# A change to a kernel

A Trainium2 kernel in Tile. Each change is traced through the code before it is run; then its result is given, and at the end why.

## The inputs

From the reference program:

~~~python
D_MODEL = 1024
BATCH = 1
SEQ = 256
DEPTH = 1
N_MIXERS = 4
EPS = 1e-6
CONV_WIDTH = 31
HGRN_EXPAND = 128
HGRN_HEADS = D_MODEL // HGRN_EXPAND
HGRN_CHUNK = 64
POOL_WINDOWS = (2, 4, 8, 16)
POOL_GROUPS = len(POOL_WINDOWS)
POOL_DIM = D_MODEL // POOL_GROUPS
SB_HEADS = 16
SB_HEAD_DIM = D_MODEL // SB_HEADS
SB_BLOCK = 128
MOE_GROUPS = 4
MOE_EXPERTS_PER_GROUP = 8
MOE_EXPERTS = MOE_GROUPS * MOE_EXPERTS_PER_GROUP
MOE_TOP_K = 2
MOE_HIDDEN = D_MODEL // 2
MOE_BLOCK = 128
DEPTH_2 = 2
N_A = DEPTH_2 // 2
N_B = DEPTH_2 - N_A
H_A = 16
NOPE_A = 64
ROPE_A = 32
V_A = 64
Q_LORA = 768
KV_LORA = 256
WIDTH_A = H_A * V_A
QBLOCK = 128
H_B = 16
HD_B = 64
WIDTH_B = H_B * HD_B
MOBA_BLOCK = 256
MOBA_TOPK = 3
QCHUNK = 8
THETA = 10000.0
LN_EPS = 1e-5
RMS_EPS = 1e-6
ALPHA = (2 * DEPTH_2) ** 0.25
BETA = (8 * DEPTH_2) ** (-0.25)
_drawn_inputs = setup_inputs
def setup_inputs(seed=0):
    out = dict(first_inputs(seed))
    for name, value in second_inputs(seed + 1).items():
        if name != "x":
            out[name + "_2"] = value
    return out
def setup_inputs(seed=0):
    import zlib
    import numpy as np
    out = dict(_drawn_inputs(seed))
    spreads = {}
    factors = {'ada_b': 3.007,
     'norm_mix_g': 5.403,
     'conv_b_in': 8.0,
     'conv_b_dw': 7.356,
     'conv_ln_g': 4.909,
     'conv_ln_b': 6.692,
     'moe_b_rg': 8.0,
     'moe_b_re': 8.0,
     'mla_q_norm_2': 8.0,
     'mla_kv_norm_2': 8.0}
    for name, (base, spread) in spreads.items():
        noise = np.random.default_rng([zlib.crc32(name.encode()), seed]).standard_normal(out[name].shape)
        drawn = base * np.exp(spread * noise) if base else spread * noise
        out[name] = __import__('jax').numpy.asarray(drawn.astype(out[name].dtype))
    for name, factor in factors.items():
        out[name] = (out[name] * factor).astype(out[name].dtype)
    return out
~~~

## The kernel

This version passes the check below. Parts that the changes do not touch are left out, as marked.

~~~python
from contextlib import ExitStack
import concourse.bass as bass
import concourse.tile as tile
from concourse import mybir
F32 = mybir.dt.float32
F32R = mybir.dt.float32r
I32 = mybir.dt.int32
AF = mybir.ActivationFunctionType
OP = mybir.AluOpType
AX = mybir.AxisListType
P = 128
T = 256
NT = 2
D = 1024
KD = 8
E = 32
NS = E - 1
FIXED = 4
FH = 512
CAP = 64
TAPS = 31
PADL = 31
UW = PADL + T
VW = 284
EPS = 1e-6
NH = 16
QL = 768
KVL = 256
RD = 32
ALPHA = 4.0 ** 0.25
LN_EPS = 1e-5
BIG = 1.0e30
V_C, V_AB, V_MIX, V_FFN, V_BIN, V_BDW, V_LNG, V_LNB, V_QN, V_KN, V_FIN = 0, 8, 56, 64, 72, 88, 96, 104, 112, 118, 120
V_ROWS = 128
W_LG, W_LB = 0, 8
# ... lines 36 to 38 left out
CONV_PE = (4, 5, 6, 7)
VV_N = (1, 2)
VV_ACT = [(n, b) for n in VV_N for b in range(4)]
WSP = 4
HALVED = (3,)
ADA_AT = (2, 3)
CONV = ((0,), (4,), (1,), (5,), (6,), (2, 3), (7,))
PRE = 1
LAST_CUT = 4
RING_A = 3
RING_B = 3
RING_D_AT = (1, 2)
RING_D = 2
OVF_AT = 20
TC_ACT = (1,3,5,7)
SPLIT_AHEAD = 2
TC_FIRST = 3
TC_TAGS = ("pt", "pt", "sc2", "sc3")
KR_ACT = 1
KN_ACT = (1, 3)
ROT_Q = ("pj","sc3")
ROT_KV = ("pj", "sc0", "sc3", "sc1")
ROT_Q0 = ("pj", "pj")
ROT_OUT = ("pj", "pj", "sc0", "sc1")
ROT_B = ("pj", "pj", "sc0", "sc1")
QC_ACT = (0,1)
SPLIT_FIRST = 2
SPLIT_EARLY = 2
GATE_A = ()
GATE_B = (0, 1)
OUT_A = 4, 1
OUT_B = 4, 2
WARM = 3
SPLIT_WAIT = 2
FIN_ACT = ((0, 1), (1, 0))
CQ_FIRST = 2
def pieces():
    out = []
    def add(shape, *key):
        out.append((key, shape))
    def add_ada(v):
        for h in range(2):
            add((KD, 512), "ada", v * D + h * 512)
# ... lines 82 to 92 left out
    def add_moe(e, part):
        add(((KD, FH), (KD, FH), (4, D))[part], "moe", e, part)
# ... lines 95 to 117 left out
PIECES, WO_AT, MOE_FROM, MOE_TO = pieces()
class Weights:
    def __init__(self, nc, pools, ahead):
        self.nc, self.pools, self.ahead = nc, pools, ahead
        self.src, self.tiles, self.nload, self.nget, self.cap = [], [], 0, 0, 1 << 30
        self.named, self.cuts = {}, {}
    def add(self, ap, shape, pool=None):
        if pool is None:
            pool = self.pools.pop(0)
            self.pools.append(pool)
        self.src.append((ap, shape, pool))
    def fill(self, upto):
        while self.nload < min(upto, self.cap, len(self.src)):
            ap, shape, pool = self.src[self.nload]
            if callable(ap):
                ap = ap()
            n = 1
            for s in shape:
                n *= s
            t = self.named.get(pool, pool).tile([P, 4096], F32, name="w", tag="w")
            v = t[:, :n]
            if len(shape) == 2:
                v = v.rearrange("p (a b) -> p a b", a=shape[0])
            elif len(shape) == 3:
                v = v.rearrange("p (a b c) -> p a b c", a=shape[0], b=shape[1])
            h = n // self.cuts.get(self.nload, 1)
            for i in range(0, n, h):
                self.nc.sync.dma_start(t[:, i:i + h], ap[:, i:i + h])
            self.tiles.append(v)
            self.nload += 1
    def peek(self, n):
        self.fill(self.nget + n + 1)
        return self.tiles[self.nget + n]
    def get(self):
        i = self.nget
        self.fill(i + 1 + self.ahead)
        self.nget += 1
        t = self.tiles[i]
        self.tiles[i] = None
        return t
def build(tc, A, out, dbg=None, stop=None):
# ... lines 159 to 161 left out
    PSUM = bass.MemoryType.PSUM
    def dump(name, t):
        if name in dbg:
            nc.sync.dma_start(dbg[name], t)
    def mm(o, l, r, start, stop):
        ins = nc.tensor.matmul(o, l, r, start=start, stop=stop)
        if pe_order:
            tc.keep_in_program_order(ins)
        return ins
    def tr(o, i):
        ins = nc.tensor.transpose(o, i, ident)
        if pe_order:
            tc.keep_in_program_order(ins)
    pe_order = []
    const = ctx.enter_context(tc.tile_pool(name="const", bufs=1))
    ring_a = ctx.enter_context(tc.tile_pool(name="ring_a", bufs=RING_A))
    ctxR, ctxE = ExitStack(), ExitStack()
    ring_b = ctxR.enter_context(tc.tile_pool(name="ring_b", bufs=RING_B))
# ... lines 180 to 187 left out
    W = Weights(nc, order, 2 * (RING_A + RING_B))
    slot_expert = {}
    def expert_weights(i, n):
        if i not in slot_expert:
            slot_expert.clear()
            slot_expert[i] = nc.values_load(eidx[0:1, i:i + 1], engines=[mybir.EngineType.SP], min_val=i, max_val=i + 1,
                                            skip_runtime_bounds_check_because="an index and a comparison's result")
        return A["moe"][bass.ds(slot_expert[i], 1), n].rearrange("o p n -> p (o n)")
    flat, at = A["wst"], 0
# ... lines 197 to 215 left out
    rt = ctxR.enter_context(tc.tile_pool(name="rt", bufs=1))
    ctxH = ExitStack()
    hx = ctxH.enter_context(tc.tile_pool(name="hx", bufs=1, side="right"))
    pre = ctxB.enter_context(tc.tile_pool(name="pre", bufs=1))
    cst = const.tile([P, C_SEL], F32, name="cst")
    cstp = pre.tile([P, C_N - C_SEL], F32, name="cstp")
    vec = pre.tile([P, V_ROWS], F32, name="vec")
    vecl = const.tile([P, V_ROWS - V_QN], F32, name="vecl")
    x2 = pre.tile([P, NT, D], F32, name="x2")
    vraw = pre.tile([P, P], F32, name="vraw")
# ... lines 226 to 233 left out
    ones = pre.tile([P, P], F32, name="ones")
    nc.vector.memset(ones, 1.0)
    mean1 = pre.tile([P, P], F32, name="mean1")
    nc.vector.memset(mean1, 1.0 / D)
    crep = pre.tile([P, KD, 32], F32, name="crep")
    nident = pre.tile([P, P], F32R, name="nident")
    nc.vector.tensor_scalar(nident, ident, -1.0, None, op0=OP.mult)
    modc = const.tile([P, 48], F32, name="modc")
    zeros = pre.tile([P, 74], F32, name="zeros")
    nc.vector.memset(zeros, 0.0)
    aff = const.tile([P, 2, KD], F32, name="aff")
    small = const.tile([P, 16], F32, name="small")
    expn = const.tile([P, 8], F32, name="expn")
    nc.gpsimd.memset(expn, -0.5)
    def rsqrt(dst, ss, scale, eps):
        n = dst.shape[-1]
        nc.vector.tensor_scalar(dst, ss, scale, eps, op0=OP.mult, op1=OP.add)
        return nc.gpsimd.tensor_tensor(out=dst, in0=dst, in1=expn[:, :n], op=OP.pow)
    def split(hi, lo, src, eng=None):
        a = nc.scalar.copy(hi, src)
        return a, (eng or nc.vector).tensor_sub(lo, src, hi.bitcast(F32))
    def scaled_split(hi, lo, src, g):
        a = nc.scalar.activation(hi, src, AF.Identity, scale=g)
        return a, nc.vector.scalar_tensor_tensor(lo, src, g, hi.bitcast(F32), op0=OP.mult, op1=OP.subtract)
    def ada_steps(pt, w, ks, bias=None):
        for k in ks:
            j = k % 4
            if k >= 4 and bias is not None:
                r = V_AB + bias + j
                mm(pt[32 * j:32 * j + 32, P * j:P * j + P], ident[:, r:r + 1].to_broadcast([P, 32]), vraw, False, False)
            mm(pt[32 * j:32 * j + 32, :], crep[:, k, :], w[:, k, :], k < 4, k >= 4)
    def ada_sums(psp, w, bias=None):
        pt = psp.tile([P, 512], F32, name="adp", tag="adp")
        ada_steps(pt, w, range(KD), bias)
        return pt
    def ada_part(psp, pool, ps=None, bias=None):
        pt = ada_sums(psp, W.get(), bias)
        if ps is None:
            ps = pool.tile([P, 512], F32, name="ads", tag="ads")
        nc.scalar.copy(ps, pt)
        return ps
    def ada_cols(v, psp, pool):
        for h in range(2):
            ps = ada_part(psp, pool)
            pc = psp.tile([P, 4, 4, 32], F32, name="adc", tag="adc")
            for q in range(4):
                nc.tensor.transpose(pc[:, q].rearrange("p j r -> p (j r)"), ps[:, P * q:P * q + P], ident)
            c = slice(8 * v + 4 * h, 8 * v + 4 * h + 4)
            nc.vector.reduce_sum(modc[:, c], pc[:, :, :, 0], axis=AX.X)
            nc.vector.tensor_add(modc[:, c], modc[:, c], vec[:, V_AB + 8 * v + 4 * h:V_AB + 8 * v + 4 * h + 4])
    wk = ctxB.enter_context(tc.tile_pool(name="wk", bufs=2))
    ctxP = ExitStack()
    xy = ctxP.enter_context(tc.tile_pool(name="xy", bufs=1))
    ctxV = ExitStack()
    cv = ctxV.enter_context(tc.tile_pool(name="cv", bufs=1))
    ctxS = ExitStack()
    wsp = ctxS.enter_context(tc.tile_pool(name="wsp", bufs=WSP))
    psA = ctxB.enter_context(tc.tile_pool(name="psA", bufs=1, space=PSUM))
    psU = ctxB.enter_context(tc.tile_pool(name="psU", bufs=2, space=PSUM))
    wr = pre.tile([P, KD, 36], F32, name="wr")
    br = pre.tile([P, 36], F32, name="br")
    wdw = pre.tile([P, KD, TAPS], F32, name="wdw")
    pv = psU.tile([P, P], F32, name="pv", tag="tp")
# ... lines 297 to 307 left out
    sq = xy.tile([P, D], F32, name="sq", tag="up")
    st = pre.tile([P, 8], F32, name="st")
# ... lines 310 to 312 left out
    xn = xy.tile([P, NT, D], F32, name="xn", tag="y")
    for t in range(NT):
        nc.vector.tensor_scalar(xn[:, t, :], x2[:, t, :], st[:, 2 + t:3 + t], None, op0=OP.mult)
    def transpose_k(src, k):
        pt = psU.tile([P, T], F32, name="pt", tag="tp")
        for t in range(NT):
            nc.tensor.transpose(pt[:, P * t:P * t + P], src[:, t, P * k:P * k + P], ident)
        return pt
    ada_cols(1, psA, wk)
    xT = xy.tile([P, KD, T], F32, name="xT", tag="up")
# ... lines 323 to 328 left out
    def halves(w, c0):
        ws = []
        for i in range(2):
            wh = wsp.tile([P, 4, P], F32R, name="wh", tag="wh")
            wl = wsp.tile([P, 4, P], F32R, name="wl", tag="wl")
            split(wh, wl, w[:, 4 * i:4 * i + 4, c0:c0 + P])
            ws.append((wh, wl))
        return ws
    first = halves(W.peek(2), 0)
    ada_cols(0, psA, wk)
    hh = hx.tile([P, KD, T], F32R, name="hh")
    hl = hx.tile([P, KD, T], F32R, name="hl")
# ... lines 341 to 345 left out
    y = xy.tile([P, KD, T], F32, name="y", tag="y")
    def uproj(w, c0, ws=None):
        ws = ws or halves(w, c0)
        pu = psU.tile([P, T], F32, name="pu", tag="pu")
        n = 0
        for k in range(KD):
            wh, wl = ws[k // 4]
            for l, r in ((wh, hh), (wh, hl), (wl, hh)):
                mm(pu, l[:, k % 4, :], r[:, k, :], n == 0, n == 23)
                n += 1
        return pu
    def conv_taps(ms):
        for k in range(TAPS):
            for m in ms:
                u = up[:, m, k + 1:k + 1 + T]
                if k == 0:
                    nc.vector.tensor_scalar(y[:, m, :], u, wdw[:, m, 0:1], vec[:, V_BDW + m:V_BDW + m + 1],
                                            op0=OP.mult, op1=OP.add)
                else:
                    nc.vector.scalar_tensor_tensor(y[:, m, :], u, wdw[:, m, k:k + 1], y[:, m, :],
                                                   op0=OP.mult, op1=OP.add)
    def conv_pe(m, n):
        py = psU.tile([P, T], F32, name="py", tag="pu")
        cvp = (cv, cv2)[n % 2]
        vs = []
        wb = cvp.tile([P, 4, 8, 32], F32, name="wb")
        nc.scalar.dma_start(wb.rearrange("p b g c -> p (b g c)"), A["wbd"][n])
        for b in range(4):
            vv = cvp.tile([P, VW], F32, name="vv", tag=f"vv{b}")
# ... lines 375 to 377 left out
            else:
                pvv = psU.tile([P, VW], F32, name="pvv", tag="tp")
# ... lines 380 to 388 left out
    for q in range(4):
        w = W.get()
        for i in range(2):
# ... lines 392 to 394 left out
            if up is None:
                up = xy.tile([P, KD, UW], F32, name="up", tag="up")
                nc.gpsimd.memset(up[:, :, 0:PADL], 0.0)
            sg = wk.tile([P, T], F32, name="sg", tag="sg")
# ... lines 399 to 405 left out
    cv2 = ctxV.enter_context(tc.tile_pool(name="cv2", bufs=1))
    ring_c = ctxE.enter_context(tc.tile_pool(name="ring_c", bufs=1, side="right"))
# ... lines 408 to 410 left out
    mp = wk.tile([P, T], F32, name="mp", tag="mp", bufs=1)
    CONV_ORDER = [k for g in CONV for k in g]
    asum = wk.tile([P, T], F32, name="asum", tag="asum", bufs=1)
    def running_sum(i, acc, new, first):
        if i == first + 1:
            nc.gpsimd.tensor_add(acc, y[:, CONV_ORDER[first], :], new)
        elif i > first:
            nc.gpsimd.tensor_add(acc, acc, new)
    def products(col, src, stop):
        for t in range(NT):
            mm(pst[:, col + t:col + t + 1], src[:, P * t:P * t + P], mean1[:, 0:1], False, stop and t == NT - 1)
    def chunk_stats(i, k):
        sub = nc.vector.tensor_sub(y[:, k, :], y[:, k, :], mp)
        s2 = wk.tile([P, T], F32, name="s2", tag="sg" if i < 6 else "ads")
# ... lines 425 to 439 left out
    g2b = rt.tile([P, D], F32, name="g2b")
    def ada_at(i):
# ... lines 442 to 445 left out
        if i == ADA_AT[1]:
            ada_cols(3, psA, wk)
            sw = pre.tile([P, KD, 36], F32, name="sw")
            s36 = pre.tile([P, 36], F32, name="s36")
            nc.vector.tensor_tensor(out=sw, in0=wr, in1=modc[:, 24:32].unsqueeze(2).to_broadcast([P, KD, 36]), op=OP.mult)
            nc.vector.reduce_sum(s36, sw.rearrange("p k n -> p n k"), axis=AX.X)
            pc36 = psA.tile([P, 36], F32, name="pc36", tag="adc")
# ... lines 453 to 456 left out
    for group in CONV:
# ... lines 458 to 461 left out
        for k in group:
            if i == PRE - 1:
                pmp = psA.tile([P, T], F32, name="pmp", tag="pmu")
# ... lines 465 to 467 left out
                pms = psA.tile([P, T], F32, name="pms", tag="pmu")
                pst = psA.tile([P, 4], F32, name="pst", tag="adr")
# ... lines 470 to 472 left out
            elif i >= PRE:
                if i == KD - 1:
                    pe_order.append(1)
                chunk_stats(i, k)
            ada_at(i)
# ... lines 478 to 481 left out
    wsp = ctxP.enter_context(tc.tile_pool(name="wsp", bufs=WSP))
    xt = ctxP.enter_context(tc.tile_pool(name="xt", bufs=1))
    g1b = xt.tile([P, D], F32, name="g1b")
    nc.scalar.dma_start(g1b, A["vecs"][V_AB + 16:V_AB + 24, :].rearrange("r c -> (r c)").unsqueeze(0).to_broadcast([P, D]))
    def rows_of(w, k, in_order=False):
        wh = wsp.tile([P, 512], F32R, name="wh", tag="wh")
        wl = wsp.tile([P, 512], F32R, name="wl", tag="wl")
        for a in split(wh, wl, w[:, k, :]):
            if in_order:
                keep(a)
        return wh, wl
    keep = tc.keep_in_program_order
    wo = W.peek(wo_at - W.nget)
    wos = [rows_of(wo, k, True) for k in range(2)]
    def centre(*ks):
        for k in ks:
            keep(nc.vector.tensor_sub(y[:, k, :], y[:, k, :], pms))
    ga = [W.get(), W.get()]
    pga = [psA.tile([P, 512], F32, name="adp", tag=tag) for tag in ("adp", "adc")]
    gate1 = [wk.tile([P, 512], F32, name="ads", tag="ads") for h in range(2)]
    ada_steps(pga[0], ga[0], range(0, 6))
    keep(nc.vector.tensor_copy(st[:, 0:4], pst))
    keep(nc.vector.tensor_mul(st[:, 2:4], st[:, 2:4], st[:, 2:4]))
    keep(nc.vector.scalar_tensor_tensor(st[:, 0:2], st[:, 0:2], EPS, st[:, 2:4], op0=OP.add, op1=OP.subtract))
    nc.gpsimd.tensor_tensor(out=st[:, 0:2], in0=st[:, 0:2], in1=expn[:, 0:2], op=OP.pow)
    keep(nc.scalar.activation(small[:, 8:9], small[:, 0:1], AF.Silu))
    centre(0, 1)
    wos.append(rows_of(wo, 2, True))
    rst = wk.tile([P, T], F32, name="rst", tag="mp", bufs=1)
    for t in range(NT):
        keep(nc.vector.tensor_scalar(rst[:, P * t:P * t + P], ident, st[:, t:t + 1], None, op0=OP.mult))
    prs = psA.tile([P, T], F32, name="prs", tag="adr")
    mm(prs, ones, rst, True, True)
    ada_steps(pga[0], ga[0], range(6, 8))
    ada_steps(pga[1], ga[1], range(KD))
    wos.append(rows_of(wo, 3, True))
    del wo
    yh = xy.tile([P, KD, T], F32R, name="yh", tag="up")
    yl = xt.tile([P, KD, T], F32R, name="yl")
    yss = []
    for k in range(KD + 1):
        if k < KD:
            keep(nc.vector.tensor_mul(y[:, k, :], y[:, k, :], prs))
            yss.append(wk.tile([P, T], F32, name="ysl", tag="ht"))
            keep(nc.scalar.activation(yss[k], y[:, k, :], AF.Silu, scale=vec[:, V_LNG + k:V_LNG + k + 1],
                                      bias=vec[:, V_LNB + k:V_LNB + k + 1]))
            keep(nc.scalar.copy(yh[:, k, :], yss[k]))
            if k < 2:
                keep(nc.scalar.copy(gate1[k], pga[k]))
        if k:
            keep(nc.vector.tensor_sub(yl[:, k - 1, :], yss[k - 1], yh[:, k - 1, :].bitcast(F32)))
        if k + 2 < KD:
            centre(k + 2)
    del yss, ga, pga
    x2T = y
    pl = psA.tile([P, 72], F32, name="pl", tag="pmu")
    mm(pl, ones, zeros[:, 0:72], True, False)
    ss = pre.tile([P, 2, NT], F32, name="ss")
    def wout(po, t, k, wh, wl):
        c = slice(P * t, P * t + P)
        mm(po, yh[:, k, c], wh, k == 0, False)
        mm(po, yl[:, k, c], wh, False, False)
        mm(po, yh[:, k, c], wl, False, k == KD - 1)
    def residual(h, t, po, cut):
        n = 512 // cut
        for i in range(cut):
            c = slice(512 * h + n * i, 512 * h + n * i + n)
            r = wk.tile([P, n], F32, name="rg", tag="ads")
            nc.vector.tensor_mul(r, po[:, n * i:n * i + n], g1b[:, c])
            nc.vector.tensor_add(x2[:, t, c], x2[:, t, c], r)
        r = wk.tile([P, 512], F32, name="rq", tag="rq", bufs=1)
        nc.scalar.activation(r, x2[:, t, 512 * h:512 * h + 512], AF.Square, accum_out=ss[:, h, t:t + 1])
    pts = {}
    def turn(k, ts=(0, 1)):
        if k not in pts:
            pts[k] = psU.tile([P, T], F32, name="pt", tag="tp")
        for t in ts:
            tr(pts[k][:, P * t:P * t + P], x2[:, t, P * k:P * k + P])
        if ts[-1] == NT - 1:
            (nc.vector.tensor_copy if k % 2 else nc.scalar.copy)(x2T[:, k, :], pts.pop(k))
    def router(k):
        for t in range(NT):
            mm(pl[:, 36 * t:36 * t + 36], x2T[:, k, P * t:P * t + P], wr[:, k, :], False, k == KD - 1 and t == NT - 1)
    po = [psU.tile([P, 512], F32, name="po", tag="pu") for t in range(NT)]
    w = W.get()
    for k in range(KD):
        ws = wos[k] if k < WSP else rows_of(w, k)
        for t in range(NT):
            wout(po[t], t, k, *ws)
        if k in (3, 5):
            h = k // 2 - 1
            c = slice(512 * h, 512 * h + 512)
            pr = psA.tile([P, 512], F32, name="adw", tag="adc")
            mm(pr, sel, gate1.pop(0), True, True)
            nc.vector.tensor_add(g1b[:, c], pr, g1b[:, c])
            del pr
        if k == 4:
            ada_part(psA, wk, g2b[:, 0:512], 40)
    del wos, ws
    ada_part(psA, wk, g2b[:, 512:], 44)
    for t in range(NT):
        residual(0, t, po[t], 1)
    w = W.get()
    po = [psA.tile([P, 512], F32, name="po", tag="adr"), psU.tile([P, 512], F32, name="po", tag="pu")]
    for k in range(KD - 2):
        ws = rows_of(w, k)
        for t in range(NT):
            wout(po[t], t, k, *ws)
        del ws
        for i in range(2):
            if k >= KD - 4:
                router(2 * (k - KD + 4) + i)
        for i in range(2):
            if KD - 5 <= k < KD - 3:
                turn(2 * (k - KD + 5) + i)
    ws = [rows_of(w, k) for k in (KD - 2, KD - 1)]
    del w
    for t in range(NT):
        for i in range(2):
            wout(po[t], t, KD - 2 + i, *ws[i])
        residual(1, t, po[t], 1 + t)
    del ws, po
    def gate2(h):
        pr = psA.tile([P, 512], F32, name="adr", tag="adc")
        mm(pr, sel, g2b[:, 512 * h:512 * h + 512], True, True)
        return pr
    pr = gate2(0)
    nc.scalar.copy(g2b[:, 0:512], pr)
    for t in range(NT):
        for k in (4, 5):
# ... lines 612 to 617 left out
    dump("x2", x2)
    del yh, yl, y, x2T
    ctxP.close()
    xs = ctxE.enter_context(tc.tile_pool(name="xs", bufs=1, side="right"))
    ring_d = ctxE.enter_context(tc.tile_pool(name="ring_d", bufs=RING_D, side="right"))
# ... lines 623 to 626 left out
    rsqrt(st[:, 6:8], st[:, 4:6], 1.0 / D, EPS)
    nc.scalar.activation(expn[:, 4:5], st[:, 6:7], AF.Exp, scale=0.0)
    rs2 = rt.tile([P, NT], F32, name="rs2")
    nc.vector.tensor_copy(rs2, st[:, 6:8])
    xh2 = xs.tile([P, NT, D], F32R, name="xh2")
    xl2 = xs.tile([P, NT, D], F32R, name="xl2")
    dr = wk.tile([P, NT, P], F32, name="dr", tag="mp", bufs=1)
# ... lines 634 to 638 left out
    for t in range(NT):
        for j in range(2):
            pws.append(psA.tile([P, 512], F32, name="pw", tag=("adr", "adp")[j]) if t else
                       psU.tile([P, 512], F32, name="pw", tag="pu"))
# ... lines 643 to 645 left out
    def rest_of_rows(t):
        for j in range(2):
            keep(nc.scalar.copy(xl2[:, t, 512 * j:512 * j + 512], pws[2 * t + j]))
    lg = pre.tile([P, NT, 36], F32, name="lg")
# ... lines 650 to 652 left out
    posp = rt.tile([P, NT, E], F32, name="posp")
    turns = rt.tile([P, 2, E], F32, name="turns")
    eidx = rt.tile([1, E], I32, name="eidx")
    G = rt.tile([P, NT, E], F32, name="G")
    r1 = rt.tile([P, NT, 16], F32, name="r1")
# ... lines 658 to 660 left out
    g4 = rt.tile(B4, F32, name="g4")
    eq4 = pre.tile(B4, F32, name="eq4")
    em = pre.tile(B32, F32, name="em")
    t32 = rt.tile(B32, F32, name="t32")
    oh1 = rt.tile(B32, F32, name="oh1")
    oh2 = rt.tile(B32, F32, name="oh2")
    def first_max(val, n, mx, oh, tmp):
        b = [P, NT, n]
        nc.vector.reduce_max(mx, val, axis=AX.X)
        nc.vector.tensor_tensor(out=tmp, in0=val, in1=mx.to_broadcast(b), op=OP.is_lt)
        nc.vector.scalar_tensor_tensor(tmp, tmp, 64.0, i32[:, 0:n].unsqueeze(1).to_broadcast(b),
                                       op0=OP.mult, op1=OP.add)
        nc.vector.tensor_reduce(out=r1[:, :, 15:16], in_=tmp, op=OP.min, axis=AX.X)
        nc.vector.tensor_tensor(out=oh, in0=tmp, in1=r1[:, :, 15:16].to_broadcast(b), op=OP.is_equal)
# ... lines 675 to 683 left out
    first_max(em, E, m2, oh2, t32)
    keep(nc.vector.tensor_add(em, oh1, oh2))
    nc.vector.tensor_tensor(out=r1[:, :, 4:5], in0=m2, in1=m1, op=OP.subtract)
    keep(nc.scalar.activation(g4, g4, AF.Exp))
    keep(nc.scalar.copy(g2b[:, 512:], pr))
    rest_of_rows(0)
    keep(nc.scalar.activation(r1[:, :, 4:5], r1[:, :, 4:5], AF.Exp))
    rest_of_rows(1)
    pp = psA.tile([P, NT + 1, E], F32, name="pp", tag="adc")
    mm(pp[:, 0, :], tri, em[:, 0, :], True, True)
    mm(pp[:, 1, :], ones, em[:, 0, :], True, False)
    mm(pp[:, 1, :], tri, em[:, 1, :], False, True)
    mm(pp[:, 2, :], ones, em[:, 0, :], True, False)
    mm(pp[:, 2, :], ones, em[:, 1, :], False, True)
    keep(nc.vector.scalar_tensor_tensor(posp, pp[:, 0:NT, :], 1.0, em, op0=OP.add, op1=OP.mult))
    late, gone = turns[:, 0, :], turns[:, 1, :]
    keep(nc.vector.tensor_scalar(late, pp[:, 2, :], 0.5, 64.0, op0=OP.is_gt, op1=OP.mult))
    del pr, pws, pp
    ctxB.close()
    ring_f = ctxE.enter_context(tc.tile_pool(name="ring_f", bufs=1, side="right"))
    W.named["f"] = ring_f
    W.cap = moe_from + 3 * OVF_AT + 2 + RING_A + RING_B + 1 + RING_D + 1
    def take_turns():
        low, number = r1[:, 0, 14:15], slot64[:, 0:E]
        nc.vector.tensor_add(late, late, number)
        nc.vector.tensor_reduce(out=low, in_=late[:, FIXED:], op=OP.min, axis=AX.X)
        nc.vector.tensor_scalar(low, low, float(E), None, op0=OP.min)
        nc.vector.tensor_scalar(late, number, low, None, op0=OP.is_ge)
        nc.vector.tensor_scalar(gone, number, low, None, op0=OP.is_equal)
        nc.vector.scalar_tensor_tensor(eidx[:, 0:NS], late[0:1, 0:NS], -1.0, number[0:1, 0:NS], op0=OP.add, op1=OP.add)
        nc.vector.tensor_scalar(eidx[:, NS:], low[0:1, :], -1.0, None, op0=OP.add)
    def gates():
        nc.vector.reduce_sum(r1[:, :, 3:4], g4, axis=AX.X)
        nc.vector.scalar_tensor_tensor(r1[:, :, 5:6], r1[:, :, 4:5], 1.0, r1[:, :, 3:4], op0=OP.add, op1=OP.mult)
        nc.vector.reciprocal(r1[:, :, 5:6], r1[:, :, 5:6])
        nc.vector.tensor_mul(r1[:, :, 6:7], r1[:, :, 5:6], r1[:, :, 4:5])
        nc.vector.tensor_tensor(out=G, in0=oh1, in1=r1[:, :, 5:6].to_broadcast(B32), op=OP.mult)
        nc.vector.tensor_tensor(out=t32, in0=oh2, in1=r1[:, :, 6:7].to_broadcast(B32), op=OP.mult)
        nc.vector.tensor_add(G, G, t32)
    ctxC = ExitStack()
    mo = ctxC.enter_context(tc.tile_pool(name="mo", bufs=1))
    pacc = ctxC.enter_context(tc.tile_pool(name="pacc", bufs=1, space=PSUM))
    pme = ctxC.enter_context(tc.tile_pool(name="pme", bufs=2, space=PSUM))
    acc = [[pacc.tile([P, 512], F32, name=f"acc{t}{j}") for j in range(2)] for t in range(NT)]
    def one_hots(n, pcol, slots, tag="oh", first=False):
        oh = mo.tile([P, NT, n, CAP], F32R, name="oh", tag=tag)
        for t in range(NT):
            for i in range(n):
                ins = nc.vector.tensor_scalar(oh[:, t, i], slots, pcol(i, t), None, op0=OP.is_equal)
                if first:
                    keep(ins)
        return oh
    def gather(oh, xg, ks, w, pg=None):
        if pg is None:
            pg = pme.tile([P, 512], F32, name="pg", tag="x")
        for i, k in enumerate(ks):
            n = 0
            for t in range(NT):
                for x in (xh2, xl2):
                    mm(pg[:, w * i:w * i + w], x[:, t, P * k:P * k + P], oh[:, t].rearrange("p e s -> p (e s)"),
                       n == 0, n == 3)
                    n += 1
        for i, k in enumerate(ks):
            pk = pg[:, w * i:w * i + w]
            if k % 2:
                nc.vector.tensor_scalar(xg[:, k, :w], pk, aff[:, 1, k:k + 1], modc[:, 24 + k:25 + k],
                                        op0=OP.mult, op1=OP.add)
            else:
                nc.scalar.activation(xg[:, k, :w], pk, AF.Identity, scale=aff[:, 1, k:k + 1],
                                     bias=modc[:, 24 + k:25 + k])
    def scatter_matrix(oh, e):
        pt = pme.tile([P, NT, P + 2 * E], F32, name="pt2", tag="x")
        for t in range(NT):
            mm(pt[:, t, :], oh[:, t, e % 4:e % 4 + 2].rearrange("p e s -> p (e s)"), ig[:, 2 * E * t:2 * E * t + P + 2 * E],
               True, True)
        pt = pt.rearrange("p t q -> p (t q)")
        se = mo.tile([P, 2, T], F32R, name="se")
        gs = mo.tile([P, 2], F32, name="gs", tag="gs", bufs=2)
        c = slice(2 * E, 2 * E + T)
        nc.scalar.copy(se[:, 0, :], pt[:, c])
        for i in range(2):
            nc.scalar.copy(se[64 * i:64 * i + 64, 1, :], pt[64 - 64 * i:128 - 64 * i, c])
        nc.vector.tensor_reduce(out=gs, in_=pt.rearrange("p (b h e) -> p e b h", b=6, h=2)[:, e:e + 2, 0:6:5, :],
                                op=OP.add, axis=AX.XY)
# ... lines 768 to 770 left out
    def last_scatter_matrix(oh, e):
        pt = pme.tile([P, NT, P + 2 * E], F32, name="pt2", tag="pgu")
        for t in range(NT):
            mm(pt[0:64, t, :], oh[:, t, e % 4], ig[:, 2 * E * t:2 * E * t + P + 2 * E], True, True)
        pt = pt.rearrange("p t q -> p (t q)")
        se = mo.tile([P, T], F32R, name="se1", tag="hid")
        gs = mo.tile([P, 2], F32, name="gs", tag="gs", bufs=2)
        for i in range(2):
            nc.scalar.copy(se[64 * i:64 * i + 64, :], pt[0:64, 2 * E:2 * E + T])
        nc.vector.tensor_reduce(out=gs[0:64, 0:1], in_=pt[0:64].rearrange("p (b h e) -> p e b h", b=6, h=2)[:, e:e + 1, 0:6:5, :],
                                op=OP.add, axis=AX.XY)
        nc.vector.tensor_copy(gs[64:128, 0:1], gs[0:64, 0:1])
        return se, gs
    def gated_scatter_matrix(pc, gc, slots):
        pt = pme.tile([P, T], F32, name="pt3", tag="x")
        for t in range(NT):
            go = mo.tile([P, 2, CAP], F32, name="go", tag="hid")
            for i in range(2):
                nc.vector.tensor_scalar(go[:, i], slots, pc[:, t:t + 1], gc[:, t:t + 1], op0=OP.is_equal, op1=OP.mult)
            tr(pt[:, P * t:P * t + P], go.rearrange("p e s -> p (e s)"))
            del go
        se = mo.tile([P, T], F32, name="sef", tag="se")
        nc.scalar.copy(se, pt)
        return se
    def proj_in(pgu, i, xs, w, k0=0, n=KD):
        for k in range(k0, k0 + n):
            for j in range(2):
                mm(pgu[64 * j:64 * j + 64, 256 * i:256 * i + 256], xs(k), w[:, k - k0, 256 * j:256 * j + 256],
                   k == 0, k == KD - 1)
    def hidden(pgu):
        hid = mo.tile([P, 256], F32, name="hid", tag="hid")
        nc.scalar.activation(hid, pgu[:, 0:256], AF.Silu)
        nc.vector.tensor_mul(hid, pgu[:, 256:512], hid)
        return hid
    def hidden_t(hid):
        pt = pme.tile([P, 256], F32, name="pth", tag="x")
        for q in range(2):
            tr(pt[:, P * q:P * q + P], hid[:, P * q:P * q + P])
        hT = mo.tile([P, 2, 2, CAP], F32, name="hTe", tag="hTe")
        nc.vector.tensor_copy(hT, pt.rearrange("p (q j s) -> p q j s", q=2, j=2))
        return hT
    def proj_out(hT, swap, w, between=None, tag="x"):
        pys = pme.tile([P, 512], F32, name="pys", tag=tag)
        for c in range(4):
            j, q = c // 2, c % 2
            if c == 2 and between is not None:
                between()
            for i in range(2):
                o = 512 * (i ^ swap)
                mm(pys[64 * i:64 * i + 64, :], hT[:, q, j, :], w(c, o), c == 0, c == 3)
        return pys
    def overflow():
        with tc.For_i(0, E, 1) as e:
            ex = nc.values_load(eidx[0:1, bass.ds(e, 1)], engines=[mybir.EngineType.Pool], min_val=0, max_val=E - 1,
                                skip_runtime_bounds_check_because="an index of an expert")
            pc = mo.tile([P, NT], F32, name="pc", tag="pc")
            gc = mo.tile([P, NT], F32, name="gc", tag="gc")
# ... lines 828 to 830 left out
            def part(n, k, c=0):
                wt = mo.tile([P, 512], F32, name="wo", tag="yh1")
                q = (D * k + c) if n == 2 else 512 * k
                nc.gpsimd.dma_start(wt, A["moe"][bass.ds(ex, 1), n, :, q:q + 512].rearrange("o p n -> p (o n)"))
                return wt
            so = mo.tile([P, CAP], F32, name="so", tag="so")
            xg = mo.tile([P, KD, CAP], F32, name="xgo", tag="yl0")
            for r in range(1, T // CAP + 1):
# ... lines 839 to 842 left out
                pgu = pme.tile([P, 512], F32, name="pgu", tag="x")
# ... lines 844 to 849 left out
                ys = mo.tile([P, 512], F32, name="yse", tag="yh0")
                for j in range(2):
                    nc.vector.tensor_mul(ys[64 * j:64 * j + 64, :], pys[64 * j:64 * j + 64, :],
                                         g2b[64 * j:64 * j + 64, 512 * j:512 * j + 512])
                del pys, hid
                for t in range(NT):
                    for j in range(2):
                        mm(acc[t][j], se[64 * j:64 * j + 64, P * t:P * t + P], ys[64 * j:64 * j + 64, :], False, False)
                del se, ys
    def scatter(item, t, first, last, js=(1, 0)):
        for j in js:
            for q in range(2):
                ins = mm(acc[t][j], item[0][:, j, P * t:P * t + P], item[1][j][q], first and q == 0, last and q == 1)
        return ins
    def start(e, xg, i, pgu, w, half=None):
        k0, n = (0, KD) if half is None else (KD // 2 * half, KD // 2)
        proj_in(pgu, i, lambda k: xg[:, k, CAP * (e % 4):CAP * (e % 4) + CAP], w[:, k0:k0 + n], k0, n)
    def group(e):
        return (one_hots(4, lambda i, t: posp[:, t, e + i:e + i + 1], slot64, first=e == 0),
                mo.tile([P, KD, 4 * CAP], F32, name="xg", tag="xg"))
    def most_slots(mxi):
        mx = mo.tile([P, 2], F32, name="mx")
        nc.vector.reduce_max(mx[:, 0:1], posp.rearrange("p t e -> p (t e)"), axis=AX.X)
        pm = pme.tile([1, P], F32, name="pm", tag="x")
        nc.tensor.transpose(pm, mx[:, 0:1], ident)
        nc.vector.reduce_max(mx[0:1, 1:2], pm, axis=AX.X)
        nc.vector.tensor_copy(mxi, mx[0:1, 1:2])
    mxi = rt.tile([1, 1], I32, name="mxi")
    nxt = group(0)
    take_turns()
    W.fill(W.nget + W.ahead)
    gates()
    for q in range(4):
        gather(*nxt, range(2 * q, 2 * q + 2), 4 * CAP, acc[q // 2][q % 2])
    drop = mo.tile([P, NT, 2], F32, name="drop")
    for c in (posp, G):
        d = mo.tile([P, NT, E], F32, name="d", tag="so")
# ... lines 887 to 898 left out
    ig = mo.tile([P, P + 4 * E], F32R, name="ig")
    nc.scalar.copy(ig[:, 2 * E:2 * E + P], ident)
    for t in range(NT):
        c = (P + 2 * E) * t
        nc.scalar.copy(ig[:, c:c + E], G[:, t, :])
        nc.vector.tensor_sub(ig[:, c + E:c + 2 * E], G[:, t, :], ig[:, c:c + E].bitcast(F32))
    oh, xg = nxt
    nxt = done = hid = hn = None
    def ahead():
        nonlocal hn
        hn = hidden_t(hid)
    def put():
        for t in range(NT):
            scatter(done, t, e < 4, False)
    for e in range(NS):
        if e == OVF_AT:
            put()
        if e == OVF_AT:
            W.cap = 1 << 30
            rv = nc.values_load(mxi[0:1, 0:1], min_val=0, max_val=T + CAP)
            with tc.If(rv > CAP):
                overflow()
            rd = mo.tile([P, NT], F32, name="rd")
            nc.vector.reciprocal(rd, rs2)
            dg = mo.tile([P, 2, NT, P], F32R, name="dg", tag="yt")
# ... lines 924 to 930 left out
        if e == 0:
            pgu = pme.tile([P, 512], F32, name="pgu", tag="pgu")
# ... lines 933 to 938 left out
        if e + 1 < NS:
            pgu = pme.tile([P, 512], F32, name="pgu", tag="pgu")
# ... lines 941 to 946 left out
        if e % 2 == 0:
# ... lines 948 to 961 left out
            if e + 1 < NS:
                y = [[mo.tile([P, 512], F32R, name=f"y{q}{j}", tag=f"y{q}{j}") for q in "hl"] for j in range(2)]
            else:
                yz = mo.tile([P, 2, 512], F32R, name="yz", tag="xg")
# ... lines 966 to 977 left out
        yt = mo.tile([P, 512], F32, name="yt", tag="yt")
# ... lines 979 to 990 left out
    xq = ctxD.enter_context(tc.tile_pool(name="xq", bufs=1, side="right"))
    x2 = xq.tile([P, NT, D], F32, name="x3")
    sp = ctxD.enter_context(tc.tile_pool(name="sp", bufs=4, side="right"))
    class Splits:
        def __init__(self):
            self.plan, self.ready, self.held, self.n = [], [], {}, 0
            self.after = ()
        def add(self, piece, view, shape):
            self.plan.append((piece, view, shape))
        def make(self):
# ... lines 1001 to 1013 left out
            h = sp.tile([P, 1024], F32R, name="sh", tag="sh")[:, :m].rearrange(pat, **kw)
            l = sp.tile([P, 1024], F32R, name="sl", tag="sl")[:, :m].rearrange(pat, **kw)
# ... lines 1016 to 1020 left out
        def get(self):
            while self.n < len(self.plan) and len(self.ready) <= SPLIT_AHEAD:
                self.make()
            return self.ready.pop(0)
    S = Splits()
    def plan_chunks(piece, cs, k=KD):
        for c in cs:
            S.add(piece, lambda w, c=c: w[:, :, P * c:P * c + P], (k, P))
    def plan_rows(piece, n):
        for k0 in range(0, KD, 2):
            S.add(piece, lambda w, k0=k0: w[:, k0:k0 + 2, :], (2, n))
    def plan_kv(c, s_):
        S.add("ukv", lambda w: w.rearrange("p k (h s d) -> p k h s d", s=2, d=64)[:, :, 8 * c:8 * c + 8, s_, :],
              (2, 8, 64))
    def plan_q(i):
        for c in (2, 0, 1):
            S.add(f"uq{i}", lambda w, c=c: (w.rearrange("p k (h d) -> p k h d", d=96)[:, :, :, 64:96] if c == 2 else
                                            w.rearrange("p k (h d) -> p k h d", d=96)[:, :, 2 * c:2 * c + 2, 0:64]),
                  (6, 4, 32) if c == 2 else (6, 2, 64))
# ... lines 1040 to 1071 left out
    pw = pme.tile([P, 512], F32, name="pw", tag="pgu")
# ... lines 1073 to 1076 left out
    junk = mo.tile([P, KD, 4 * CAP], F32, name="junk", tag="xg").rearrange("p a b -> p (a b)")
    sts = const.tile([P, 16], F32, name="sts")
    bm = mo.tile([P, NT, 8], F32, name="bm", tag="so")
# ... lines 1080 to 1095 left out
    S.after = (a, v)[:SPLIT_WAIT]
# ... lines 1097 to 1102 left out
        S.ready, S.held = [], {}
# ... lines 1104 to 1106 left out
    tl = ctxD.enter_context(tc.tile_pool(name="tl", bufs=1))
    t8 = ctxD.enter_context(tc.tile_pool(name="t8", bufs=7))
    tw = ctxD.enter_context(tc.tile_pool(name="tw", bufs=2))
    ps = ctxD.enter_context(tc.tile_pool(name="ps", bufs=1, space=PSUM))
    tbl = tl.tile([P, T_N], F32, name="tbl")
    nc.scalar.dma_start(tbl, A["tbl"])
    one1 = tl.tile([P, 1], F32, name="one1")
    nc.vector.memset(one1, 1.0)
    v2 = tl.tile([P, 32], F32, name="v2")
    v2r = tl.tile([32, P], F32, name="v2r")
    nc.scalar.dma_start(v2r, A["vecs2"])
    def tab(a, n=T):
        return tbl[:, a:a + n]
    def rows(*aps):
        t = big("rows", shape=(2, D))
        for i, ap in enumerate(aps):
            nc.scalar.dma_start(t[:, i, :], ap.to_broadcast([P, D]))
        return t
    def big(name, dt=F32, shape=(KD, T)):
        return t8.tile([P, *shape], dt, name=name, tag="t8")
    def to_channels(ts, src, g_col, b_col, hi, lo):
        c = slice(P * ts[0], P * ts[-1] + P)
        n = P * len(ts)
        for k in range(KD):
            tag = TC_TAGS[k % len(TC_TAGS)]
            pt = ps.tile([P, n], F32, name="pt", tag=tag, bufs=2 if tag == "pt" else 1)
# ... lines 1133 to 1138 left out
            xf = tw.tile([P, n], F32, name="xf", tag="xf")
# ... lines 1140 to 1148 left out
    def accumulator(n):
        tag = rotation.pop(0)
        rotation.append(tag)
        return ps.tile([P, n], F32, name="pj", tag=tag, bufs=2 if tag == "pj" else 1)
    def proj_t(wh, wl, kk, xh, xl):
        po = accumulator(T)
        for k in range(kk):
            mm(po, wh(k), xh[:, k, :], k == 0, False)
            mm(po, wh(k), xl[:, k, :], False, False)
            mm_last[:] = mm(po, wl(k), xh[:, k, :], False, k == kk - 1),
        return po
    mm_last = []
    def chunk_t(kk, xh, xl, pat=None):
        wh, wl = S.get()
        if pat is not None:
            wh, wl = wh.rearrange(pat), wl.rearrange(pat)
        return proj_t(lambda k: wh[:, k], lambda k: wl[:, k], kk, xh, xl)
    def proj_tok(n, xh, xl, held=2, cut=1):
        pieces = [(0, accumulator(n), slice(0, n))]
        for i in range(cut):
            pieces.append((1, accumulator(n // cut), slice(n // cut * i, n // cut * (i + 1))))
        def part(t, po, cols, k0, wh, wl):
            c = slice(P * t, P * t + P)
            for k in range(2):
                q = k0 + k
                mm(po, xh[:, q, c], wh[:, k, cols], q == 0, False)
                mm(po, xl[:, q, c], wh[:, k, cols], False, False)
                mm(po, xh[:, q, c], wl[:, k, cols], False, q == KD - 1)
# ... lines 1177 to 1181 left out
        ws = [S.get() for i in range(held)]
# ... lines 1183 to 1187 left out
    def rope_end():
        dst, raw, rh, rl, rot, cos, sin = ropes.pop(0)
        pr = ps.tile([P, T], F32, name="pr", tag="pt", bufs=2)
# ... lines 1191 to 1196 left out
        t1 = tw.tile([P, T], F32, name="t1", tag="xf")
# ... lines 1198 to 1203 left out
    def rope_flush():
        while ropes:
            rope_end()
    spare = [0, 1, 2]
    def rope_t(dst, pin, rot, cos, sin):
        raw = tw.tile([P, T], F32, name="raw", tag="raw")
        nc.scalar.copy(raw, pin)
        rh = rl = last = None
        if rot.dtype == F32R:
            spare.append(spare.pop(0))
            rh, rl = (cqh[:, 2 * spare[0] + i] for i in range(2))
            last = split(rh, rl, raw)[1]
        ropes.append((dst, raw, rh, rl, rot, cos, sin))
        if len(ropes) > 1:
            rope_end()
        return last
    mask = tab(T_MASK)
    def scores(q, k):
        sc = [ps.tile([P, 384], F32, name=f"sc{h}", tag=f"sc{h}") for h in range(4)]
        for t in range(NT):
            n = P * (t + 1)
            o = P * t
            for h in range(4):
                mm(sc[h][:, o:o + n], q(h)[:, P * t:P * t + P], k(h)[:, 0:n], True, True)
        return sc
    def softmax(t, sc, scale, nscale):
        n = P * (t + 1)
        o = P * t
        sm = tw.tile([P, 4, n], F32, name="sm", tag=f"sm{t}")
        st = tw.tile([P, 16], F32, name="st", tag="st", bufs=4)
# ... lines 1234 to 1241 left out
        return sm, st
    def exps(t, sm, st, scale):
        for h in range(4):
            nc.scalar.activation(sm[:, h, :], sm[:, h, :], AF.Exp, bias=st[:, 4 + h:5 + h],
                                 scale=scale if isinstance(scale, float) else scale[:, t:t + 1],
                                 accum_out=st[:, 8 + h:9 + h])
        nc.vector.reciprocal(st[:, 12:16], st[:, 8:12])
    def attend(i, probs, v, sgate, ogh, ogl):
        pts = [tw.tile([P, 384], F32, name="pT", tag="pT", bufs=4) for j in range(4)]
        for t in range(NT):
# ... lines 1252 to 1254 left out
            for kc in range(t + 1):
                pt = ps.tile([P, 4, P], F32, name="ptp", tag="pt", bufs=2)
# ... lines 1257 to 1264 left out
        for c in range(2):
            po = ps.tile([P, T], F32, name="po", tag="pt", bufs=2)
# ... lines 1267 to 1273 left out
            og = tw.tile([P, T], F32, name="og", tag="xf")
            nc.vector.tensor_mul(og, po, sgate[:, c, :])
            split(ogh[:, cc, :], ogl[:, cc, :], og)
    def mixer(xh, xl, queries, keys, v, scale, nscale, ogh, ogl, gate_first):
# ... lines 1278 to 1280 left out
        for i in range(4):
# ... lines 1282 to 1284 left out
            sg = tw.tile([P, 2, T], F32, name="sg", tag="sg")
# ... lines 1286 to 1300 left out
    def out_norm(xtok, ogh, ogl, write, held, cut):
        z = big("z", shape=(NT, D))
        bs = tw.tile([P, NT, 2 * cut, 6], F32, name="bs", tag="bs")
        mv = tw.tile([P, NT, 2], F32, name="mv", tag="mv")
        rs = tw.tile([P, NT, 2], F32, name="rs", tag="rs")
# ... lines 1306 to 1342 left out
    cqh = tl.tile([P, 6, T], F32R, name="cqh")
    cql = tl.tile([P, 6, T], F32R, name="cql")
    sqq = big("sqq", shape=(6, T))
    def latent_q(i):
        pq = chunk_t(KD, xh, xl)
        a, v = scaled_split(cqh[:, i, :], cql[:, i, :], pq, vecl[:, i:i + 1])
        nc.scalar.activation(sqq[:, i, :], pq, AF.Square)
        if 0 < i < 5:
            nc.gpsimd.tensor_add(sqq[:, 0, :], sqq[:, 0, :], sqq[:, i, :])
        return v
    for i in range(CQ_FIRST):
        latent_q(i)
    ckh = tl.tile([P, 2, T], F32R, name="ckh")
    ckl = tl.tile([P, 2, T], F32R, name="ckl")
    for k in range(2):
        pt = ps.tile([P, T], F32, name="ptc", tag="pt", bufs=2)
# ... lines 1359 to 1362 left out
    kr4 = tl.tile([P, NT, 3, RD], F32, name="kr4")
    nc.vector.tensor_copy(kr4, kr3.unsqueeze(2).to_broadcast([P, NT, 3, RD]))
    ptk = ps.tile([P, T], F32, name="ptk", tag="sc2")
# ... lines 1366 to 1394 left out
    with tc.issue_after(pn_last.ins):
        pst = ps.tile([P, 8], F32, name="pst", tag="pt", bufs=2)
# ... lines 1397 to 1399 left out
        rq = tl.tile([P, 2 * NT], F32, name="rq")
# ... lines 1401 to 1406 left out
        wh, wl = (z.rearrange("p k h d -> p k (h d)") for z in S.get())
# ... lines 1408 to 1416 left out
    pv2 = ps.tile([P, 32], F32, name="pv2", tag="pt", bufs=2)
# ... lines 1418 to 1420 left out
    def mla_q(i):
        qc = tw.tile([P, 4, T], F32, name="qc", tag="qn")
# ... lines 1423 to 1438 left out
    def write4(t, z, mu, rs):
        r, nmr = rs[:, 0:1], rs[:, 1:2]
        nc.vector.scalar_tensor_tensor(nmr, mu, -1.0, r, op0=OP.mult, op1=OP.mult)
        for q in range(4):
            c = slice(256 * q, 256 * q + 256)
            if q % 2:
                a = nc.scalar.activation(x4n[:, t, c], z[:, c], AF.Identity, scale=r, bias=nmr)
            else:
                v = nc.vector.tensor_scalar(x4n[:, t, c], z[:, c], mu, r, op0=OP.subtract, op1=OP.mult)
        return a, v
# ... lines 1449 to 1454 left out
    def x4_part(m, after):
        with tc.issue_after(after.ins):
            t, c = m // 4, slice(512 * (m // 2 % 2), 512 * (m // 2 % 2) + 512)
            if m % 2:
                nc.vector.tensor_add(x4[:, t, c], x4[:, t, c], gb[:, 1, c])
            else:
                nc.vector.tensor_mul(x4[:, t, c], x4n[:, t, c], gb[:, 0, c])
# ... lines 1462 to 1465 left out
    def values(h):
        pvv = proj_tok(512, xh, xl)
        for t in range(NT):
            nc.scalar.mul(v[:, t, 512 * h:512 * h + 512], pvv[t][0], 0.5)
# ... lines 1470 to 1477 left out
    def moba_q(i):
        qn = tw.tile([P, 2, T], F32, name="qn", tag="qn")
        for c in range(2):
            rope_t([qn[:, c, :]], chunk_t(KD, xh, xl), r64, tab(T_COSB), tab(T_SINB))
        return lambda h: qn[64 * (h % 2):64 * (h % 2) + 64, h // 2, :]
# ... lines 1483 to 1504 left out
def host(inputs):
# ... lines 1506 to 1538 left out
    for dim, cc, ss, rr in ((RD, T_COSA, T_SINA, T_R32), (64, T_COSB, T_SINB, T_R64)):
# ... lines 1540 to 1543 left out
        tb[:, cc:cc + T] = np.tile(cos.T, (P // dim, 1))
        tb[:, ss:ss + T] = np.tile(sin.T, (P // dim, 1))
# ... lines 1546 to 1574 left out
def kernel(**inputs):
# ... lines 1576 to 1580 left out
    aps = {n: nc.dram_tensor("in_" + n, v.shape, mybir.dt.from_np(v.dtype), kind="ExternalInput").ap()
           for n, v in arrays.items()}
    out = nc.dram_tensor("out", (T, D), F32, kind="ExternalOutput").ap()
# ... lines 1584 to 1588 left out
~~~

## The check

Each version is built for the chip and then run in the instruction-level simulator with its race detector on. The run must end, and the outputs must be finite and agree with the reference within bounds. A version can fail by a data race, a semaphore race, a deadlock, NaN or inf, wrong values, a read of memory that it has not written, or a refusal by the build. The simulator fills memory that was never written with NaN and refuses most reads of bytes that still belong to an earlier tile. Tile gives a tile its slot at its first write; tiles of one tag take their slots in the order in which the code first writes them, while other ready work may be reordered; a deadlock over slots is found when the kernel is built. The race detector takes semaphore waits and drains, with what follows from them, as order. Queue order serves between TensorE's matmuls and transposes, except in the row-tile case below; on another engine it does not order a compute instruction's write after an earlier compute instruction's read, whatever the distance. It also counts as data races, when nothing orders them, two engines on one PSUM bank and 32-partition quadrant, reads included; two matmuls from different row tiles of one tiling mode into one bank and quadrant; and two Pool instructions in which different Q7 cores both read or both write the same 16 partitions, the cores being counted from each operand's start partition. A wait on an engine's compute instruction covers its earlier compute instructions. Most reads of SBUF or PSUM bytes last written under another tensor's name are refused, padding included.

## Change 1, to the kernel above

~~~diff
--- before.py
+++ after.py
@@ -518,24 +518,7 @@
     del wo
     yh = xy.tile([P, KD, T], F32R, name="yh", tag="up")
     yl = xt.tile([P, KD, T], F32R, name="yl")
-    yss = []
-    for k in range(KD + 1):
-        if k < KD:
-            keep(nc.vector.tensor_mul(y[:, k, :], y[:, k, :], prs))
-            yss.append(wk.tile([P, T], F32, name="ysl", tag="ht"))
-            keep(nc.scalar.activation(yss[k], y[:, k, :], AF.Silu, scale=vec[:, V_LNG + k:V_LNG + k + 1],
-                                      bias=vec[:, V_LNB + k:V_LNB + k + 1]))
-            keep(nc.scalar.copy(yh[:, k, :], yss[k]))
-            if k < 2:
-                keep(nc.scalar.copy(gate1[k], pga[k]))
-        if k:
-            keep(nc.vector.tensor_sub(yl[:, k - 1, :], yss[k - 1], yh[:, k - 1, :].bitcast(F32)))
-        if k + 2 < KD:
-            centre(k + 2)
-    del yss, ga, pga
     x2T = y
-    pl = psA.tile([P, 72], F32, name="pl", tag="pmu")
-    mm(pl, ones, zeros[:, 0:72], True, False)
     ss = pre.tile([P, 2, NT], F32, name="ss")
     def wout(po, t, k, wh, wl):
         c = slice(P * t, P * t + P)
@@ -564,10 +547,30 @@
             mm(pl[:, 36 * t:36 * t + 36], x2T[:, k, P * t:P * t + P], wr[:, k, :], False, k == KD - 1 and t == NT - 1)
     po = [psU.tile([P, 512], F32, name="po", tag="pu") for t in range(NT)]
     w = W.get()
-    for k in range(KD):
-        ws = wos[k] if k < WSP else rows_of(w, k)
-        for t in range(NT):
-            wout(po[t], t, k, *ws)
+    ys = [None] * KD
+    for k in range(-1, KD):
+        n = k + 1
+        if n < KD:
+            keep(nc.vector.tensor_mul(y[:, n, :], y[:, n, :], prs))
+            ys[n] = wk.tile([P, T], F32, name="ysl", tag="ht")
+            keep(nc.scalar.activation(ys[n], y[:, n, :], AF.Silu, scale=vec[:, V_LNG + n:V_LNG + n + 1],
+                                      bias=vec[:, V_LNB + n:V_LNB + n + 1]))
+            keep(nc.scalar.copy(yh[:, n, :], ys[n]))
+            if n < 2:
+                keep(nc.scalar.copy(gate1[n], pga[n]))
+                pga[n] = ga[n] = None
+        if n:
+            keep(nc.vector.tensor_sub(yl[:, k, :], ys[k], yh[:, k, :].bitcast(F32)))
+            ys[k] = None
+        if n + 2 < KD:
+            centre(n + 2)
+        if WSP <= n < KD:
+            wos.append(rows_of(w, n, True))
+        if not n:
+            continue
+        for t in range(NT):
+            wout(po[t], t, k, *wos[k])
+        wos[k] = None
         if k in (3, 5):
             h = k // 2 - 1
             c = slice(512 * h, 512 * h + 512)
@@ -577,7 +580,9 @@
             del pr
         if k == 4:
             ada_part(psA, wk, g2b[:, 0:512], 40)
-    del wos, ws
+    del wos, pms
+    pl = psA.tile([P, 72], F32, name="pl", tag="pmu")
+    mm(pl, ones, zeros[:, 0:72], True, False)
     ada_part(psA, wk, g2b[:, 512:], 44)
     for t in range(NT):
         residual(0, t, po[t], 1)
@@ -725,6 +730,7 @@
     pacc = ctxC.enter_context(tc.tile_pool(name="pacc", bufs=1, space=PSUM))
     pme = ctxC.enter_context(tc.tile_pool(name="pme", bufs=2, space=PSUM))
     acc = [[pacc.tile([P, 512], F32, name=f"acc{t}{j}") for j in range(2)] for t in range(NT)]
+    oh_last = []
     def one_hots(n, pcol, slots, tag="oh", first=False):
         oh = mo.tile([P, NT, n, CAP], F32R, name="oh", tag=tag)
         for t in range(NT):
@@ -732,6 +738,7 @@
                 ins = nc.vector.tensor_scalar(oh[:, t, i], slots, pcol(i, t), None, op0=OP.is_equal)
                 if first:
                     keep(ins)
+                    oh_last.append(ins)
         return oh
     def gather(oh, xg, ks, w, pg=None):
         if pg is None:
@@ -876,9 +883,10 @@
         nc.vector.tensor_copy(mxi, mx[0:1, 1:2])
     mxi = rt.tile([1, 1], I32, name="mxi")
     nxt = group(0)
-    take_turns()
+    with tc.issue_after(oh_last[-1].ins):
+        take_turns()
+        gates()
     W.fill(W.nget + W.ahead)
-    gates()
     for q in range(4):
         gather(*nxt, range(2 * q, 2 * q + 2), 4 * CAP, acc[q // 2][q % 2])
     drop = mo.tile([P, NT, 2], F32, name="drop")
~~~

### Trace

1. Hunks in diff order.
 - Hunk 1: the `yss` loop and its `del yss, ga, pga` are removed, along with the early `pl` (psA tag "pmu") and its zeroing matmul. `x2T = y` stays.
 - Hunk 2: a merged loop `for k in range(-1, KD)` with `n = k + 1`. It touches `y`, `yh`, `yl`, `ys` (wk tag "ht", two slots), `gate1` ("ads"), `pga` ("adp", "adc"), `wos` (wsp tags "wh"/"wl", four slots each) and `po` (psU "pu").
 - Hunk 3: `del wos, pms`, with `pl` and its zeroing matmul placed after the loop.
 - Hunks 4 and 5: the list `oh_last`, appended in `one_hots` when `first`.
 - Hunk 6: `take_turns()` and `gates()` under `tc.issue_after(oh_last[-1].ins)`, with `W.fill` after both.

2. Loop trips by hand.
 - k=-1, n=0: y[0] times `prs`, Silu into ys[0], copy to yh[0], gate1[0] from pga[0], centre(2), then `continue`.
 - k=0, n=1: the same for chunk 1, then yl[0] = ys[0] - yh[0], centre(3), then `wout` on chunk 0 with wos[0].
 - k=3, n=4: chunk 4, yl[3], centre(6), rows 4 appended as wos[4], `wout` on chunk 3, then the gate part with h=0.
 - k=4, n=5: centre(7), rows 5, `wout` 4, `ada_part`.
 - k=7, n=8: only yl[7], then `wout` 7.
 - `wout` k reads yh[k], written at trip n=k, and yl[k], written just above it. All eight chunks are covered. The chunks of `centre` are 0, 1, then 2 to 7, each before its multiplication by `prs`. Every read has an earlier traced write, so Tile sees the dependency.

3. Can the four wsp slots deadlock now that row splits come one trip earlier? Rows 4 at k=3 take the slot of wos[0]. Its last readers are the `wout(po[t], t, 0, ...)` calls traced at k=0, and `wos[k] = None` follows there. Rows 5, 6 and 7 need chunks 1, 2 and 3, read at k=1, 2 and 3, while the splits come at k=4, 5 and 6. Each split therefore waits only on matmuls at least three trips older. The splits are now kept in order: on ScalarE wh[4] follows the copy of yh[4], and on VectorE wl[4] follows centre(6). The awaited `wout` 0 needs yh[0], yl[0] and wos[0], all earlier in both kept orders. There is no cycle.

4. The "ht" slots: ys[2] takes the slot of ys[0] at n=2. The last reader of ys[0] is the subtraction into yl[0], at n=1, earlier in VectorE's kept order. The Silu of chunk n waits on the subtraction of chunk n-2, whose inputs are older. At n=7 the wait is on ys[5], subtracted at n=6. The old loop had the same distance, and its two slots suffice by this count.

5. Does the TensorE order make a ring with the gates? `mm` keeps program order because `pe_order` is non-empty by then. At k=3 `pr` takes tag "adc", formerly pga[1], whose last reader is the copy to gate1[1] at n=1. At k=4 `ada_part` takes "adp", formerly pga[0], copied at n=0. At k=5 "adc" is reused after the first `pr` is added into `g1b`. `gate1.pop(0)` first happens at k=3, after both indexed uses at n=0 and n=1. `prs` stays on "adr" through n=7, and the next "adr" user is the later `po`. The two "pu" tiles are first written by `wout` 0 and nothing else takes that tag in the loop. Every tag is handed over forwards in time.

6. Weights: `w = W.get()` now precedes the loop while `ga` is still held. `wo` was `W.peek(wo_at - W.nget)` and two gets for `ga` follow, so this get returns the same wo tile that rows 0 to 3 came from, and rows 4 to 7 come from `w` too. The count and order of gets are unchanged, so the same pieces are loaded. Can the earlier fill lock up because `ga`'s ring slots are not yet dropped? `ahead` is 12 against six slots in ring_a and ring_b, so loads are traced before the tiles they replace are finished with; the DMA waits for the readers. The readers of `ga` are `ada_steps` matmuls, already traced and not dependent on these loads. That closes.

7. `pl`: the first `router(...)` call is in the second half's loop, and the zeroing matmul is traced before it. The slot "pmu" last held `pms`, whose last reads are centre(7) at n=5. As the Trainium skill's PSUM page states, a first matmul clears bits over its bank and quadrants, so what shares the bank matters. `pl` is alone in that tag, and `pms` is dead. VectorE reading `pms` against TensorE writing `pl` is ordered by the slot hand-over. The later `router` matmuls accumulate onto columns 0 to 71, which the zeroing matmul covers on all 128 partitions.

8. Python names: `del pms` removes a variable that `centre` captures, which is legal in Python 3, and no printed call of `centre` follows. The old `del wos, ws` becomes `del wos, pms`; `ws` is bound again by the second half's loop before its `del ws`. `pga` and `ga` end as lists of None. `n` is a variable of `build`; whether a left-out lazy lambda captures it cannot be read, though `expert_weights` takes its own `n`. `x2T = y` is only an alias, and `turn` writes through it after the loop.

9. Bank conflicts: VectorE reads the `prs` bank and ScalarE reads the `pga` banks while TensorE writes the "pu" banks. These are different live tiles, hence different banks. The Trainium skill says collisions go by bank and quadrant, so overlapped work here does not meet.

10. `issue_after`: `oh_last` is filled by `group(0)`, whose call passes `first=e == 0`, giving 2 × 4 = 8 entries, all VectorE. `take_turns` and `gates` are wholly VectorE, so each instruction gets an edge behind the last one-hot. Can the one-hots wait on those two? They read `posp` and `slot64` and write the `mo` tile, whose space is freed by the ctxB users. None of those printed users reads `eidx`, `G` or anything else `take_turns` or `gates` produces. No cycle.

11. Moving `gates()` before `W.fill`: `gates` reads `g4`, `r1`, `oh1` and `oh2`, all written earlier, and writes `G`, `t32` and r1 columns 3, 5 and 6; `take_turns` uses column 14. `W.fill` still follows the writes to `eidx`, so `values_load` reads a written value under the same name. `G` is first read later by `ig` and `drop`.

12. No tile size or buffer count grows, so space is unchanged. Of the left-out lines, only unseen uses of `n` could matter. The riskiest new access is the kept split of row 4 into the slot of wos[0], closed by `wout` 0 being traced at k=0. The rearrangement only interleaves the same arithmetic in a consistent order, and the forecast is that it passes.

Verdict before the run: it passes the check (chance of passing: 88 in 100).

### Result

The version passed the check.

## Why change 1 passed

A near version deadlocked:

~~~text
DeadlockException: Deadlock detected!
Tile pl_1450 (needed by I-1451, InstMatmult from kernel.py::167) is waiting for a slot of tag 'pmu' of pool 'psA' (bufs=1); all of that tag's slots are held by pms_910.
Tile wh_1504 (needed by I-1506, InstTensorCopy from kernel.py::253) is waiting for a slot of tag 'wh' (without tag= or offset=, a tile's tag is its name) of pool 'wsp' (bufs=4); all of that tag's slots are held by wh_1398, wh_1402, wh_1425, wh_1444.
Tile w_1044 (needed by I-1045, InstDMACopy from kernel.py::145) is waiting for a slot of tag 'w' (without tag= or offset=, a tile's tag is its name) of pool 'ring_a' (bufs=3); all of that tag's slots are held by w_252, w_311, w_871.
[cut]
~~~

From that version to this one:

~~~diff
--- before.py
+++ after.py
@@ -520,6 +520,4 @@
     yl = xt.tile([P, KD, T], F32R, name="yl")
     x2T = y
-    pl = psA.tile([P, 72], F32, name="pl", tag="pmu")
-    mm(pl, ones, zeros[:, 0:72], True, False)
     ss = pre.tile([P, 2, NT], F32, name="ss")
     def wout(po, t, k, wh, wl):
@@ -561,4 +559,5 @@
             if n < 2:
                 keep(nc.scalar.copy(gate1[n], pga[n]))
+                pga[n] = ga[n] = None
         if n:
             keep(nc.vector.tensor_sub(yl[:, k, :], ys[k], yh[:, k, :].bitcast(F32)))
@@ -582,5 +581,7 @@
         if k == 4:
             ada_part(psA, wk, g2b[:, 0:512], 40)
-    del wos, ga, pga
+    del wos, pms
+    pl = psA.tile([P, 72], F32, name="pl", tag="pmu")
+    mm(pl, ones, zeros[:, 0:72], True, False)
     ada_part(psA, wk, g2b[:, 512:], 44)
     for t in range(NT):
~~~

The tightest place is TensorE's queue. `mm` keeps program order once `pe_order` is filled, and the new loop splits rows 4 with `wos.append(rows_of(w, n, True))` at k=3, into slots that wait for `wout` 0.

In the near version `mm(pl, ones, zeros[:, 0:72], True, False)` stood before the loop, ahead of `wout` 0. `pl` needs the one "pmu" slot, whose holder `pms` is last read by `centre(7)` at n=5. That subtraction is kept on VectorE behind the first addition of `pr` into `g1b` (k=3). The addition needs the `pr` matmul, kept on TensorE behind `wout` 0, which waits behind `pl`: a ring. The message shows one of its links, `pl_1450` on `pms_910`; rows 4, `wh_1504` on four held `wh` tiles, wait behind the ring. The rule comes from the code's kept orders and the message.

Here `pl` is written after the loop, behind `centre(7)`, so `wout` 0 has no such predecessor. The old kernel also wrote `pl` after every `centre`.

The tags "adc" and "adp" are reused at k=3 and 4 in both versions, after the copies to `gate1`. The printed message names neither tag. The `w_1044` wait may come from the ring. The effect of each line alone was not run.

On a chip. No chip run of this version is shown, and a pass in the simulator leaves that open.

The trace in hindsight. The forecast was right. Steps 3 and 7 decided it: wsp slots, and `pl` after the last read of `pms` at n=5.

Step 12's reason is not enough: "closed by `wout` 0 being traced at k=0". The near version traces it at k=0 too and deadlocks; it must also hold that no earlier matmul in TensorE's kept order waits for the slot of `pms`. Step 3's list of what `wout` 0 needs, "yh[0], yl[0] and wos[0]", leaves out TensorE's earlier kept matmuls, so the move of `pl` was not tied to rows 4.

Step 8 left a doubt on left-out lines about `n`; the pass settles it for this check, with the doubts of steps 6 and 10 on cycles.

To carry over. When loops are merged on an engine kept in program order, check every earlier kept instruction that awaits a slot: its holder's last reader must not stand behind work that waits for the later instructions.
